# A change to a kernel

A Trainium2 kernel in Tile. Each change is traced through the code before it is run; then its result is given, and at the end why.

## The inputs

From the reference program:

~~~python
D_MODEL = 1024
BATCH = 1
SEQ = 512
DEPTH = 1
N_META = 16
D_FF = 2816
EPS = 1e-6
FOURIER_GROUPS = 8
FOURIER_GROUP_DIM = 64
D_FOURIER = FOURIER_GROUPS * FOURIER_GROUP_DIM
D_SCONV = 512
SCONV_WIDTH = 3
DN_HEADS = 4
DN_HEAD_DIM = 128
D_DN = DN_HEADS * DN_HEAD_DIM
DN_CONV_WIDTH = 3
CHUNK = 64
N_BRANCH = 3
PROJ_SIZES = (D_FOURIER, 3 * D_SCONV, 3 * D_DN, D_DN, 2 * DN_HEADS, 2 * DN_HEADS, N_BRANCH * D_MODEL)
D_IN_PROJ = D_FOURIER + 3 * D_SCONV + 3 * D_DN + D_DN + 4 * DN_HEADS + N_BRANCH * D_MODEL
kernel_name = "hybrid_fourier_shortconv_gdn_encoder"
_drawn_inputs = setup_inputs
def setup_inputs(seed: int = 0) -> dict:
    key = jax.random.key(seed)
    ks = jax.random.split(key, 20)
    f32 = jnp.float32
    def dense(k, shape, fan_in):
        return jax.random.normal(k, shape, f32) * fan_in ** -0.5
    x = jax.random.normal(ks[0], (BATCH, SEQ, D_MODEL), f32)
    meta_tokens = jax.random.normal(ks[1], (N_META, D_MODEL), f32)
    norm_gains = 1.0 + 0.05 * jax.random.normal(ks[2], (DEPTH, 6, D_MODEL), f32)
    ffn1_wi = dense(ks[3], (DEPTH, D_MODEL, 2 * D_FF), D_MODEL)
    ffn1_wo = dense(ks[4], (DEPTH, D_FF, D_MODEL), D_FF)
    ffn2_wi = dense(ks[5], (DEPTH, D_MODEL, 2 * D_FF), D_MODEL)
    ffn2_wo = dense(ks[6], (DEPTH, D_FF, D_MODEL), D_FF)
    w_in = dense(ks[7], (DEPTH, D_MODEL, D_IN_PROJ), D_MODEL)
    sconv_w = dense(ks[8], (DEPTH, SCONV_WIDTH, D_SCONV), SCONV_WIDTH)
    dn_conv_w = dense(ks[9], (DEPTH, DN_CONV_WIDTH, 3 * D_DN), DN_CONV_WIDTH)
    dn_A_log = jnp.log(jax.random.uniform(ks[10], (DEPTH, 2, DN_HEADS), f32, 1.0, 16.0))
    dt = jnp.exp(jax.random.uniform(ks[11], (DEPTH, 2, DN_HEADS), f32,
                                    math.log(1e-3), math.log(1e-1)))
    dn_dt_bias = dt + jnp.log(-jnp.expm1(-dt))
    dn_norm = 1.0 + 0.05 * jax.random.normal(ks[12], (DEPTH, DN_HEAD_DIM), f32)
    w_fourier = dense(ks[13], (DEPTH, D_FOURIER, D_MODEL), D_FOURIER)
    w_sconv_out = dense(ks[14], (DEPTH, D_SCONV, D_MODEL), D_SCONV)
    w_dn_out = dense(ks[15], (DEPTH, D_DN, D_MODEL), D_DN)
    w_out = dense(ks[16], (DEPTH, D_MODEL, D_MODEL), D_MODEL)
    return {"x": x, "meta_tokens": meta_tokens, "norm_gains": norm_gains,
            "ffn1_wi": ffn1_wi, "ffn1_wo": ffn1_wo, "ffn2_wi": ffn2_wi, "ffn2_wo": ffn2_wo,
            "w_in": w_in, "sconv_w": sconv_w, "dn_conv_w": dn_conv_w, "dn_A_log": dn_A_log,
            "dn_dt_bias": dn_dt_bias, "dn_norm": dn_norm, "w_fourier": w_fourier,
            "w_sconv_out": w_sconv_out, "w_dn_out": w_dn_out, "w_out": w_out}
def setup_inputs(seed=0):
    import zlib
    import numpy as np
    out = dict(_drawn_inputs(seed))
    spreads = {}
    factors = {'dn_norm': 3.975}
    for name, (base, spread) in spreads.items():
        noise = np.random.default_rng([zlib.crc32(name.encode()), seed]).standard_normal(out[name].shape)
        drawn = base * np.exp(spread * noise) if base else spread * noise
        out[name] = __import__('jax').numpy.asarray(drawn.astype(out[name].dtype))
    for name, factor in factors.items():
        out[name] = (out[name] * factor).astype(out[name].dtype)
    return out
~~~

## The kernel

This version passes the check below. Parts that the changes do not touch are left out, as marked.

~~~python
import math
from contextlib import ExitStack
import numpy as np
import concourse.bass as bass
import concourse.tile as tile
from concourse import bass_utils, mybir
F32 = mybir.dt.float32
F32R = mybir.dt.float32r
I32 = mybir.dt.int32
AF = mybir.ActivationFunctionType
ALU = mybir.AluOpType
PSUM = bass.MemoryType.PSUM
DRAM = bass.MemoryType.DRAM
P = 128
NM = 16
S = 512
L = S + NM
D = 1024
FF = 2816
KD = D // P
KF = FF // P
HN = L // 2
NH = 4
EPS = 1e-6
# ... lines 25 to 31 stand in the diff
AB = 3.0
KB = 5
SB0 = 4
SB1 = 5
FIN = 10.0
FV = 4.0
KN = 13.0
SC = 1.8
# ... lines 40 to 47 left out
NFOLD = L // 2 + 1
# ... lines 49 to 57 left out
def constants():
    c = np.zeros((P, NCONST), np.float32)
    def put(n, a):
        o, w = _C[n]
        c[:, o:o + w] = a
    i = np.arange(P)
    same = (i[:, None] // 64) == (i[None, :] // 64)
    put("triF", same & (i[:, None] <= i[None, :]))
    put("triB", same & (i[:, None] >= i[None, :]))
    put("bones", same)
    put("sel0", (i[:, None] < 64) & np.ones((1, P), bool))
    put("sel1", (i[:, None] >= 64) & np.ones((1, P), bool))
    q = np.arange(64)
    put("i64", (i[:, None] % 64) == q[None, :])
    put("mF", np.where((i[:, None] % 64) <= q[None, :], 0.0, -1e30))
    put("mB", np.where((i[:, None] % 64) >= q[None, :], 0.0, -1e30))
    put("mrow", (i < NM)[:, None])
    put("epsc", np.full((P, 1), EPS))
    ang = 2 * np.pi * (np.outer(q, q) % 64) / 64
    sc = 1.0 / math.sqrt(L * 64)
    for n, f in (("c64", np.cos(ang)), ("s64", np.sin(ang))):
# ... lines 79 to 81 left out
        put(n, b)
    n = np.arange(3 * P)
    k = np.arange(NTAB)
    a2 = 2 * np.pi * (np.outer(n, k) % L) / L
# ... lines 86 to 88 left out
class Cols:
    def __init__(self, a, m, b, joined):
        self.u = slice(a, b)
        self.halves = (slice(a, m), slice(m, b))
        self.joined = joined
ALLC = Cols(0, HN, L, False)
NEAR = Cols(NM - 4, HN + 6, L, False)
REAL = Cols(NM, NM + S // 2, L, True)
class Out:
    def __init__(self, full, half):
        self.full, self.half = full, half
# ... lines 100 to 102 left out
    def matmul(self, out, lhsT, rhs, **kw):
        n = 1
        for d in rhs.shape[1:]:
            n *= d
        m = 1
        for d in lhsT.shape[1:]:
            m *= d
        if rhs.dtype == F32R:
            self.at += max(0.107, n / 2400 + 0.0025)
        else:
            self.at += 4 * max(0.0535 * m / P, n / 2400)
        return self.e.matmul(out, lhsT, rhs, **kw)
    def transpose(self, *a):
        self.at += 0.109
        return self.e.transpose(*a)
class K:
    def __init__(self, tc, A, ctx):
        self.tc, self.nc, self.A = tc, tc.nc, A
        self.n = 0
        self.sides = []
# ... lines 123 to 128 stand in the diff
        self.pb = e(tc.tile_pool(name="pb", bufs=4, space=PSUM))
        self.pd = e(tc.tile_pool(name="pd", bufs=4, space=PSUM))
    def uid(self, s):
        self.n += 1
        return f"{s}_{self.n}"
    def t(self, pool, tag, shape, dt=F32, bufs=None):
        kw = {} if bufs is None else {"bufs": bufs}
        return pool.tile(shape, dt, tag=tag, name=self.uid(tag), **kw)
    def big(self):
        return self.t(self.pb, "pb", [P, 512])
    def dnp(self):
        return self.t(self.pd, "pd", [P, 512])
# ... lines 141 to 143 left out
    def xtile(self, dt=F32R):
        return self.t(self.xp, "x", [P, KD, L], dt, 2)
    def htile(self):
        return self.t(self.xp, "h", [P, KD, L])
    def ytile(self, shape=None, dt=F32):
        return self.t(self.xp, "y", shape or [P, KD, HN], dt, 2)
    def small(self):
        return self.t(self.tp, "s", [P, HN], F32, 2)
    def side(self, gen, wait):
        self.sides.append([self.T.at + wait, gen])
    def tick(self):
        for s in list(self.sides):
            if s[0] <= self.T.at:
                w = next(s[1], None)
                if w is None:
                    self.sides.remove(s)
                else:
                    s[0] = self.T.at + w
    def drain_to(self, name):
        while any(g.__name__ == name for _, g in self.sides):
            self.T.at = max(self.T.at, min(s[0] for s in self.sides))
            self.tick()
    def drain(self):
# ... lines 167 to 178 stand in the diff
        return h, l
    def split(self, h, l, src):
        self.nc.scalar.copy(h, src)
        self.nc.vector.tensor_tensor(l, src, h.bitcast(F32), op=ALU.subtract)
    def mm(self, views, w, x, wk, xk, start, stop):
        (h, l), (xh, xl) = w, x
        for i, (a, b) in enumerate(((h, xh), (h, xl), (l, xh))):
            for p, c in views:
                self.T.matmul(p, a[:, wk], b[:, xk, c], start=start and i == 0, stop=stop and i == 2)
    def outs(self, C, new=None):
        new = new or self.big
        if C.joined:
            b = new()
            w = S // 2
            return Out([(b, C.u)], [(b[:, i * w:(i + 1) * w], C.halves[i]) for i in range(2)])
        v = [(new()[:, :c.stop - c.start], c) for c in C.halves]
        return Out(v, v)
    def unit(self, src, x, C, nk=KD, new=None):
        w, o = self.load(src, nk), self.outs(C, new)
        for k in range(nk):
            if k:
                self.tick()
            self.mm(o.full, w, x, k, k, k == 0, k == nk - 1)
        return o
    def stat(self, parts):
        nc, T = self.nc, self.T
# ... lines 205 to 208 left out
        b = self.dnp()
        for i, (acc, _) in enumerate(parts):
            for j in range(n):
                T.matmul(b[:q, i * n + j:i * n + j + 1], acc[:, j * q:(j + 1) * q], self.ones[:, :1], start=True, stop=True)
# ... lines 213 to 215 left out
        for i, (_, dst) in enumerate(parts):
            b = self.dnp()
# ... lines 218 to 220 left out
            nc.scalar.copy(dst, b[:, :w])
    def root(self, ps, dst):
        self.nc.scalar.activation(dst, ps, AF.Sqrt, bias=self.eps[:ps.shape[0]])
        self.nc.vector.reciprocal(dst, dst)
    def xstat(self, C, hT, rx):
        V, ACT = self.nc.vector, self.nc.scalar
        W = C.halves[0].stop - C.halves[0].start
        parts = []
        for c in C.halves:
            acc = self.t(self.tp, "acc", [P, HN], F32, 2)[:, :W]
            ACT.activation(acc, hT[:, 0, c], AF.Square)
            for k in range(1, KD):
                sq = self.t(self.tp, "sx", [P, HN], F32, 2)[:, :W]
                ACT.activation(sq, hT[:, k, c], AF.Square)
                V.tensor_tensor(acc, acc, sq, op=ALU.add)
            parts.append((acc, rx[:, c]))
        def gen():
            for acc, dst in parts:
                ps = self.dnp()[:, :W]
                self.T.matmul(ps, self.ones, acc, start=True, stop=True)
                self.root(ps, dst)
            yield 0.0
        self.side(gen(), XW)
    def start_y(self, C):
        W = C.halves[0].stop - C.halves[0].start
        y = [self.ytile() for _ in range(2)]
        acc = [self.t(self.tp, "acc", [P, HN], F32, 2)[:, :W] for _ in range(2)]
        return y, acc
    def evict_y(self, ya, m, ps, gain=None, table=KD - 2, more=False):
        y, acc = ya
        ACT, V = self.nc.scalar, self.nc.vector
        for i, p in ps:
            w = acc[i].shape[1]
            if more:
                V.tensor_tensor(y[i][:, m, :w], y[i][:, m, :w], p, op=ALU.add)
                p = y[i][:, m, :w]
            elif gain is None:
                ACT.copy(y[i][:, m, :w], p)
            else:
                ACT.activation(y[i][:, m, :w], p, AF.Copy, scale=self.gains[:, gain, m:m + 1])
            if m == 0:
                ACT.activation(acc[i], p, AF.Square)
            else:
                sq = self.t(self.tp, "sy", [P, HN], F32, 1)[:, :w]
                ACT.activation(sq, p, AF.Square)
                V.tensor_tensor(acc[i], acc[i], sq, op=ALU.add)
            if more and gain is not None:
                ACT.activation(p, p, AF.Copy, scale=self.gains[:, gain, m:m + 1])
        if m == table:
            ACT.activation(self.junk, acc[0][:, :1], AF.Sqrt)
    def part(self, tile, x, c, w, ahead=None):
        m, flat = tile
        p = self.big()[:, :w]
        for i, (wt, a, b) in enumerate(flat):
            if ahead:
                ahead()
            self.mm([(p, c)], wt, x, a, b, i == 0, i == len(flat) - 1)
        return p
    def start(self, xT, gpre, srcs):
        nc, T, C = self.nc, self.T, ALLC
        V, ACT = nc.vector, nc.scalar
        hT = self.htile()
        x = (self.xtile(), self.xtile())
        self.rx = rx = self.t(self.tp, "rx", [P, L])
        ys = [self.ytile() for _ in range(2)]
        ws = [(ys[i // 2][:, :, (i % 2) * P:(i % 2 + 1) * P], self.t(self.wp, "wh", [P, KD, P], F32R),
               self.t(self.wp, "wl", [P, KD, P], F32R)) for i in range(len(srcs))]
        pieces = [slice(0, 1), slice(1, 2), slice(2, 4), slice(4, 6), slice(6, 8)]
        with self.tc.high_priority():
            for n, q in enumerate(pieces):
                nc.sync.dma_start(hT[:, q], xT[:, q])
                nc.sync.dma_start(ws[0][0][:, q], srcs[0][:, q])
                if n == 0:
                    nc.sync.dma_start(self.gains, self.A["gains"])
                for src, (st, _, _) in zip(srcs[1:], ws[1:]):
                    nc.sync.dma_start(st[:, q], src[:, q])
            for q in pieces:
                for i, (st, h, l) in enumerate(ws):
                    ACT.copy(h[:, q], st[:, q])
                    V.tensor_tensor(l[:, q], st[:, q], h[:, q].bitcast(F32), op=ALU.subtract)
                    if i == 0:
                        for k in range(q.start, q.stop):
                            g = self.gains[:, gpre, k:k + 1]
                            ACT.activation(x[0][:, k], hT[:, k], AF.Copy, scale=g)
                            V.scalar_tensor_tensor(x[1][:, k], hT[:, k], g, x[0][:, k].bitcast(F32),
                                                   op0=ALU.mult, op1=ALU.subtract)
        nc.sync.dma_start(self.ident, self.A["ident"])
        warm = self.dnp()
        for _ in range(WARM):
            T.matmul(warm[:, :P], self.ones, self.ones, start=True, stop=True)
        os = [self.outs(C), self.outs(C), self.outs(C, self.dnp)]
        order = [(j, k) for k in range(KB) for j in range(3)] + [(j, k) for j in range(3) for k in range(KB, KD)]
        for j, k in order:
# ... lines 314 to 320 stand in the diff
        r = self.t(self.tp, "r", [P, L])
        x = (self.xtile(), self.xtile())
        self.rx = rx = self.t(self.tp, "rx", [P, L])
        def step(i, k):
            c = C.halves[i]
            t = self.small()[:, :W]
# ... lines 327 to 332 stand in the diff
                                   op0=ALU.mult, op1=ALU.subtract)
        tiles, tx, tc, more = tail()
        for t in tiles:
            self.evict_y(ya, t[0], [(0, self.part(t, tx, tc[0], W))], table=tiles[0][0] - 1, more=more)
        post = [self.stat([(ya[1][i], r[:, C.halves[i]])]) for i in range(2)]
        def early():
            for _ in range(5):
                yield
            next(post[0])
            for _ in range(4):
                yield
            next(post[0], None)
# ... lines 345 to 347 left out
        for t in tiles:
            self.evict_y(ya, t[0], [(1, self.part(t, tx, tc[1], W, lambda: next(e, None)))], table=-1, more=more)
        for k in range(3, KD):
            step(0, k)
        switch()
        ws = [self.load(a) for a in nxt]
        os = [self.outs(C), self.outs(C), self.outs(C, self.dnp)]
        LAG = 2
        for i in range(KD + LAG):
            if i in (SB0, SB1):
                next(post[1], None)
            for j in range(3):
                k = i - (LAG if j == 2 else 0)
                if 0 <= k < KD:
                    self.mm(os[j].half[:1], ws[j], x, k, k, k == 0, k == KD - 1)
        for k in range(KD):
            step(1, k)
            for j in range(3):
                self.mm(os[j].half[1:], ws[j], x, k, k, k == 0, k == KD - 1)
        self.xstat(C, hT, rx)
        return x, os
    def finish(self, hT, ya, tail, out):
        nc, T = self.nc, self.T
        V, ACT = nc.vector, nc.scalar
        W = S // 2
        cA, cB = REAL.halves
        y, acc = ya
        tiles, tx, tc, more = tail()
# ... lines 376 to 378 left out
        r = self.t(self.tp, "r", [P, L])
        rt = self.t(self.tp, "rt", [P, 8])
        two = lambda a: a.rearrange("p k l -> p (k l)")[:, :2 * D].rearrange("p (t f) -> p t f", t=2)
        hB, oB = two(self.xtile(F32)), two(self.xtile(F32))
        ident = self.ident
        yT = []
        for t in tiles:
            self.evict_y(ya, t[0], [(0, self.part(t, tx, tc[0], W))], 5, -1, more)
        bs = []
        def early():
            for _ in range(5):
                yield
            st = self.stat([(acc[0], r[:, cA])])
            next(st)
            for _ in range(4):
                yield
            next(st, None)
            for k in range(KD):
                t = self.small()
                V.tensor_tensor(t[:, :W], y[0][:, k, :W], r[:, cA], op=ALU.mult)
                V.tensor_tensor(hT[:, k, cA], hT[:, k, cA], t[:, :W], op=ALU.add)
                (nc.sync if k % 2 else nc.scalar).dma_start(outA[:, k], hT[:, k, cA])
            for _ in range(2):
                yield
            for t in range(2):
                for f in range(2):
                    b = self.big()
                    for i in range(4):
                        T.transpose(b[:, i * P:(i + 1) * P],
                                    hT[:, 4 * f + i, cB.start + t * P:cB.start + (t + 1) * P], ident)
                        if i % 2:
                            yield
                    ACT.copy(hB[:, t, f * 512:(f + 1) * 512], b)
            bs.extend(self.big() for _ in range(2))
            yT.extend([self.dnp() for _ in range(2)] for _ in range(2))
# ... lines 414 to 418 left out
            for t in range(2):
                T.matmul(bs[t][:, :1], acc[1][:, t * P:(t + 1) * P], self.ones[:, :1], start=True, stop=False)
        e = early()
        for t in tiles[:-1]:
            self.evict_y(ya, t[0], [(1, self.part(t, tx, tc[1], W, lambda: next(e, None)))], 5, -1, more)
        p = self.part(tiles[-1], tx, tc[1], W, lambda: next(e, None))
        for _ in e:
# ... lines 426 to 428 left out
        V.tensor_tensor(z, z, p, op=ALU.add)
        ACT.activation(sq[:, :W], z, AF.Square)
        ACT.activation(z, z, AF.Copy, scale=self.gains[:, 5, last:last + 1])
# ... lines 432 to 436 left out
        for t in range(2):
            for f in range(2):
                c = slice(f * 512, (f + 1) * 512)
                V.scalar_tensor_tensor(oB[:, t, c], yT[t][f], rt[:, t:t + 1], hB[:, t, c], op0=ALU.mult, op1=ALU.add)
                (nc.sync if f else nc.scalar).dma_start(outB[:, t, c], oB[:, t, c])
    def scaled(self, dst, o, off=0):
        for p, c in o.full:
            self.nc.vector.tensor_tensor(dst[:, c.start + off:c.stop + off], p, self.rx[:, c], op=ALU.mult)
    def raw(self, dst, o, off=0):
        for p, c in o.full:
            self.nc.scalar.copy(dst[:, c.start + off:c.stop + off], p)
    def open_ffn(self):
        ctx = ExitStack()
# ... lines 450 to 490 stand in the diff
        return X, rest
    def pair_load(self, w1, w2):
        nc = self.nc
# ... lines 494 to 501 stand in the diff
            nc.sync.dma_start(fb[:, lo], w1[:, hi])
            nc.sync.dma_start(fc[:, hi], w2[:, hi])
            def put(f, a, b, w=KD, tag="w", pool=self.wp, bufs=None):
                h = self.t(pool, tag + "h", [P, w, P], F32R, bufs)
                l = self.t(pool, tag + "l", [P, w, P], F32R, bufs)
                self.split(h, l, f[:, :w])
                for n, q in ((a, lo), (b, hi)):
                    if n:
                        out[n] = (h[:, q], l[:, q])
            V.tensor_tensor(fa[:, hi], fa[:, lo], fd[:, hi], op=ALU.add)
            put(fa, 1, 5)
            V.tensor_tensor(fb[:, hi], fa[:, hi], fc[:, hi], op=ALU.add)
            put(fb, 2, 6)
            V.tensor_tensor(fc[:, lo], fd[:, hi], fc[:, hi], op=ALU.add)
            put(fc, 7, 3)
# ... lines 517 to 537 stand in the diff
            self.raw(t, o)
        o, o2, o3 = (self.unit(wi[i], x, C, new=n) for i, n in ((KF + 1, None), (2, None), (KF + 2, self.dnp)))
        self.drain()
# ... lines 541 to 564 stand in the diff
                for i, (p, q) in enumerate(((wh, xh), (wh, xl), (wl, xh))):
                    T.matmul(bank, p[:, k], q[:, k], start=start and k == 0 and i == 0, stop=k == 3 and i == 2,
# ... lines 567 to 664 stand in the diff
        mp = self.mp = ctx.enter_context(tc.tile_pool(name="mp", bufs=1))
        self.dr = ctx.enter_context(tc.tile_pool(name="dr", bufs=1, space=DRAM))
        self.dctx = ctx.enter_context(ExitStack())
        self.dp = self.dctx.enter_context(tc.tile_pool(name="dp", bufs=1))
        self.t3 = lambda: self.t(mp, "t3", [P, 530], F32, 6)
        self.t2 = lambda: self.t(mp, "t2", [P, 512], F32, 4)
        self.const = self.t(mp, "const", [P, NCONST])
        nc.sync.dma_start(self.const, A["const"])
        self.convw = self.t(mp, "convw", [P, 16, 3])
        nc.sync.dma_start(self.convw, A["convw"])
        self.dnpar = self.t(mp, "dnpar", [P, 17])
        nc.sync.dma_start(self.dnpar, A["dnpar"])
        return ctx
    def mixer(self, pre, hT):
        nc, A = self.nc, self.A
        x, os = pre
        self.x = x
        self.keep = self.t(self.dr, "keep", [P, KD, S])
        nc.sync.dma_start(self.keep, hT[:, :, NM:])
        self.tab = self.t(self.mp, "tabz", [P, 2, 3, NTAB])
        nc.sync.dma_start(self.tab, A["tab"])
        partial = self.htile()[:, :, :S]
        self.beta = None
        self.ssq = self.t(self.mp, "ssq", [P, 4, 4])
        st = self.dn_new(0)
        raws = [self.t3() for _ in range(3)]
        for b, o in zip(raws, os):
            self.raw(b, o, 1)
        o = self.unit(A["wab"], x, ALLC)
        o2 = self.unit(A["win"][17], x, NEAR)
        o3 = self.unit(A["win"][24], x, ALLC, new=self.dnp)
# ... lines 696 to 698 left out
        self.scaled(q1, o2, 1)
        for b in raws:
            v = b[:, 1:L + 1]
            nc.vector.tensor_tensor(v, v, self.rx, op=ALU.mult)
        ks = [self.qkv(st, 1, j, self.act(0, 1, j, raws[j])) for j in range(2)]
        v0 = self.t3()
        self.scaled(v0, o3, 1)
        self.rx2 = self.t(self.tp, "r", [P, L])
        nc.vector.tensor_tensor(self.rx2, self.rx, self.rx, op=ALU.mult)
        def front():
            kn = self.knorm(st, ks)
            yield next(kn)
            next(kn, None)
# ... lines 712 to 717 left out
        sh, sl = self.ytile([P, 4, S], F32R), self.ytile([P, 4, S], F32R)
# ... lines 719 to 723 left out
        self.branch(1, A["wsc"], (sh, sl), partial, True)
        kk = [self.pre(1, 1, j) for j in range(2)]
        qq = [self.pre(1, 0, j) for j in range(2)]
        self.drain()
        st = self.dn_new(1)
        self.side(self.knorm(st, [self.qkv(st, 1, j, kk[j]) for j in range(2)]), 0.0)
# ... lines 730 to 734 left out
        fh, fl = self.ytile([P, 4, S], F32R), self.ytile([P, 4, S], F32R)
        for q in range(4):
            o = self.unit(A["win"][q], x, ALLC)
# ... lines 738 to 755 left out
        def ready():
# ... lines 757 to 760 left out
            mm = self.dctx.enter_context(self.tc.tile_pool(name="mm", bufs=1))
            return self.t(mm, "mh", [P, KD, S], F32R), self.t(mm, "ml", [P, KD, S], F32R)
        mh, ml = self.branch(2, A["wdn"], (dh, dl), partial, last=last, ready=ready)
        hT = self.htile()
        nc.sync.dma_start(hT[:, :, NM:], self.keep)
        ya = self.start_y(REAL)
        CS = Cols(0, S // 2, S, True)
        NT = 3
# ... lines 769 to 774 left out
        def tail():
            ws = [(m, self.load(A["wout"][m])) for m in range(KD - NT, KD)]
            return [(m, [(w, k, k) for k in range(KD)]) for m, w in ws], (mh, ml), CS.halves, False
        return hT, ya, tail
    def branch(self, n, w, v, partial, first=False, last=None, ready=None):
# ... lines 780 to 787 left out
        def value(m, g, out):
            wt, ps = self.load(w[m], 4), self.big()
# ... lines 790 to 852 left out
    def sconv(self, q, sh, sl):
        nc, A = self.nc, self.A
# ... lines 855 to 867 left out
        nc.vector.tensor_tensor(t, t, o.full[0][0], op=ALU.mult)
# ... lines 869 to 875 left out
    def ab(self, ab):
# ... lines 877 to 883 left out
        W = [P, 4, 2, 5]
# ... lines 885 to 890 left out
        for dst, o in ((beta, 0), (la, 8)):
            for r, ts in ((P, slice(0, 4)), (16, slice(4, 5))):
                for d in range(2):
                    src = pt[:r, 0:80].rearrange("p (t k) -> p k t", t=5)[:, o + 4 * d:o + 4 * d + 4, ts]
# ... lines 895 to 898 left out
        V, ACT = nc.vector, nc.scalar
        V.tensor_tensor(la, la, b8(8), op=ALU.add)
# ... lines 901 to 903 left out
        ACT.activation(be, be, AF.Exp, scale=-1.0)
        V.tensor_scalar(f(beta), f(beta), 1.0, None, op0=ALU.add)
        V.reciprocal(f(beta), f(beta))
        V.tensor_scalar(f(s), f(e), 2.0, None, op0=ALU.add)
        V.reciprocal(f(s), f(s))
        V.tensor_tensor(f(s), f(s), f(e), op=ALU.mult)
        V.tensor_tensor(f(s2), f(s), f(s), op=ALU.mult)
        NT = 8
# ... lines 912 to 914 left out
        V.scalar_tensor_tensor(f(pl), f(pl), 1.0, f(s), op0=ALU.add, op1=ALU.mult)
        V.tensor_scalar(f(la), f(la), 0.0, None, op0=ALU.max)
        g = new("g")
        V.scalar_tensor_tensor(f(g), f(pl), 2.0, f(la), op0=ALU.mult, op1=ALU.add)
# ... lines 919 to 926 left out
        gc = new("gc")
# ... lines 928 to 931 left out
        gl = self.t(mp, "gl", [P, 2, 4, 2, 5])
# ... lines 933 to 936 left out
        self.beta, self.gc, self.eg, self.neg_eg, self.ekl, self.gl = beta, gc, eg, neg_eg, ekl, gl
# ... lines 938 to 945 left out
    def pre(self, r, kind, j):
# ... lines 947 to 957 left out
    def qkv(self, st, kind, j, u):
        nc = self.nc
        V, ACT, T = nc.vector, nc.scalar, self.T
# ... lines 961 to 992 left out
    def knorm(self, st, ks):
        nc = self.nc
        V, ACT, T = nc.vector, nc.scalar, self.T
# ... lines 996 to 1031 left out
    def rsqrt(self, dst, src, scale=1.0):
        V = self.nc.vector
        x, t = (self.t(self.mp, "rs", [P, 10], F32, 4)[:, :src.shape[1]] for _ in range(2))
        V.tensor_scalar(x, src, scale, EPS, op0=ALU.mult, op1=ALU.add)
        i = dst.bitcast(I32)
        V.tensor_scalar(i, x.bitcast(I32), 1, None, op0=ALU.logical_shift_right)
        V.tensor_scalar(i, i, -1.0, float(0x5f3759df), op0=ALU.mult, op1=ALU.add)
        for _ in range(3):
# ... lines 1040 to 1042 left out
    def dn_core(self, st, slack):
# ... lines 1044 to 1046 left out
        V, ACT, T = nc.vector, nc.scalar, self.T
# ... lines 1048 to 1050 left out
        beta, gc, eg, neg_eg, ekl = (m4(a) for a in (self.beta, self.gc, self.eg, self.neg_eg, self.ekl))
        gl = self.gl[:, :, hs].rearrange("p a h d t -> p a (h d) t")
        B4 = [P, 4, 4, 64]
        b4 = lambda a: a[:, :, 0:4, None].to_broadcast(B4)
# ... lines 1055 to 1077 left out
        V.tensor_tensor(A_, E, b4(beta), op=ALU.mult)
# ... lines 1079 to 1096 left out
        G = [P, 16, 32]
# ... lines 1098 to 1178 left out
        b, b2 = self.dnp(), self.dnp()
# ... lines 1180 to 1198 left out
        for s in range(8):
# ... lines 1200 to 1224 left out
            for j, d, hd, c, t, hf, X, Y, has in info:
                T.matmul(b[X, hd * P:(hd + 1) * P], Z[X, hd, t], vt[X, hd] if has else vn[X, j, t], start=True, stop=True)
            v1 = self.t(dp, "vp", [P, 4, P], F32, 2)
            for j, d, hd, c, t, hf, X, Y, has in info:
                ACT.activation(v1[X, hd], b[X, hd * P:(hd + 1) * P], AF.Copy, scale=beta[X, hd, t:t + 1])
            yield SC
            b = self.dnp()
            if s < 7:
                bS = [self.dnp(), self.dnp()]
                for j, d, hd, c, t, hf, X, Y, has in info:
                    T.matmul(bS[d][:, j * P:(j + 1) * P], kd[X, (s // 2) % 2, hd], v1[X, hd], start=True, stop=True)
            for j, d, hd, c, t, hf, X, Y, has in info:
                T.matmul(b[X, hd * P:(hd + 1) * P], at[X, hd, t], v1[X, hd], start=True, stop=True)
            if s < 7:
                for j, d, hd, c, t, hf, X, Y, has in info:
                    if has:
                        V.scalar_tensor_tensor(Sst[:, hd], Sst[:, hd], gl[:, hf, hd, t:t + 1], bS[d][:, j * P:(j + 1) * P],
                                               op0=ALU.mult, op1=ALU.add)
                    else:
                        V.tensor_copy(Sst[:, hd], bS[d][:, j * P:(j + 1) * P])
            for j, d, hd, c, t, hf, X, Y, has in info:
                o = b[X, hd * P:(hd + 1) * P]
                if has or not first:
                    V.tensor_tensor(O[X, j, t], O[X, j, t], o, op=ALU.add)
                else:
                    ACT.copy(O[X, j, t], o)
# ... lines 1251 to 1254 left out
    def dn_finish(self, r, sz):
        nc = self.nc
        V, ACT, T = nc.vector, nc.scalar, self.T
# ... lines 1258 to 1267 left out
        V.tensor_tensor(ss, ss, rq, op=ALU.mult)
        V.tensor_tensor(ss, ss, rq, op=ALU.mult)
        ro = self.t(self.mp, "rq", [P, 2, 4], F32, 2)
        self.rsqrt(f(ro), f(ss), 1.0 / P)
        V.tensor_tensor(ro, ro, rq, op=ALU.mult)
# ... lines 1273 to 1275 left out
        for j in range(2):
            b = self.dnp()
# ... lines 1278 to 1282 left out
def body(tc, A):
    nc = tc.nc
    with ExitStack() as ctx:
        k = K(tc, A, ctx)
        ctx.enter_context(tc.manual_schedule(engines={mybir.EngineType.PE}))
        k.dn_out = {}
        k.gains = k.t(k.cp, "gains", [P, 6, KD])
        k.ones = k.t(k.cp, "ones", [P, P])
        nc.vector.memset(k.ones, 1.0 / D)
        k.ident = k.t(k.cp, "ident", [P, P])
        k.junk = k.t(k.cp, "junk", [P, 1])
        k.eps = k.t(k.cp, "eps", [P, 1])
        nc.vector.memset(k.eps, EPS)
        pools = k.open_ffn()
        wi, wo = A["wi1"], A["wo1"]
# ... lines 1298 to 1304 stand in the diff
            pools = k.open_mixer()
        pre = k.edge(ALLC, hT, ya, 1, 2, tail, to_mixer, [A["win"][20], A["win"][21], A["win"][16]])
        hT, ya, tail = k.mixer(pre, hT)
        def to_ffn():
            nonlocal pools
# ... lines 1310 to 1317 stand in the diff
    k, m = w.shape
    return np.ascontiguousarray(w.reshape(k // P, P, m // P, P).transpose(2, 1, 0, 3))
def prep(i):
    i = {k: np.asarray(v) for k, v in i.items()}
    h = np.concatenate([i["meta_tokens"], i["x"][0]], 0)
    w = i["w_in"][0]
    wab = np.zeros((D, P), np.float32)
    wab[:, :16] = w[:, 4096:4112]
# ... lines 1326 to 1328 left out
    return {
        "xT": np.ascontiguousarray(h.T.reshape(KD, P, L).transpose(1, 0, 2)),
        "gains": np.ascontiguousarray(i["norm_gains"][0].reshape(6, KD, P).transpose(2, 0, 1)),
# ... lines 1332 to 1337 left out
            [hd(i["dn_A_log"][0]), hd(i["dn_dt_bias"][0]), i["dn_norm"][0][:, None]], 1)),
        "wf": lay(i["w_fourier"][0]), "wsc": lay(i["w_sconv_out"][0]), "wdn": lay(i["w_dn_out"][0]),
        "wout": lay(i["w_out"][0]),
    }
def unlay(o):
    n = KD * S // 2
    a = o[:, :n].reshape(P, KD, S // 2).transpose(2, 1, 0).reshape(S // 2, D)
    b = o[:, n:].reshape(P, 2, D).transpose(1, 0, 2).reshape(S // 2, D)
# ... lines 1346 to 1352 stand in the diff
        args[name] = nc.dram_tensor(f"in_{name}", a.shape, mybir.dt.from_np(a.dtype), kind="ExternalInput").ap()
    args["out"] = nc.dram_tensor("out_0", OUT, F32, kind="ExternalOutput").ap()
    with tile.TileContext(nc) as tc:
        body(tc, args)
    r = bass_utils.run_bass_kernel_spmd(nc, [arrays], core_ids=[0])
    got = r.results[0]["out_0"]
    return unlay(got)
~~~

## The check

Each version is built for the chip and then run in the instruction-level simulator with its race detector on. The run must end, and the outputs must be finite and agree with the reference within bounds. A version can fail by a data race, a semaphore race, a deadlock, NaN or inf, wrong values, a read of memory that it has not written, or a refusal by the build. The simulator fills memory that was never written with NaN and refuses most reads of bytes that still belong to an earlier tile. Tile gives a tile its slot at its first write; tiles of one tag take their slots in the order in which the code first writes them, while other ready work may be reordered; a deadlock over slots is found when the kernel is built. The race detector takes semaphore waits and drains, with what follows from them, as order. Queue order serves between TensorE's matmuls and transposes, except in the row-tile case below; on another engine it does not order a compute instruction's write after an earlier compute instruction's read, whatever the distance. It also counts as data races, when nothing orders them, two engines on one PSUM bank and 32-partition quadrant, reads included; two matmuls from different row tiles of one tiling mode into one bank and quadrant; and two Pool instructions in which different Q7 cores both read or both write the same 16 partitions, the cores being counted from each operand's start partition. A wait on an engine's compute instruction covers its earlier compute instructions. Most reads of SBUF or PSUM bytes last written under another tensor's name are refused, padding included.

## Change 1, to the kernel above

~~~diff
--- before.py
+++ after.py
@@ -25,7 +25,11 @@
 OUT = (P, KD * S)
 WARM = 9
 AHEAD = 150
-AHEAD2 = 150
+AHEAD2 = 200
+URGENT = 450
+CHUNKS = (range(0, 4), range(4, 8), range(8, 12), range(12, 17), range(17, 22))
+NU = max(len(c) for c in CHUNKS)
+FIRST = 5
 XW = 5.0
 KW = 9.0
 QW = 12.0
@@ -123,6 +127,7 @@
         self.T = Tensor(tc.nc)
         e = ctx.enter_context
         self.cp = e(tc.tile_pool(name="cp", bufs=1))
+        self.cp2 = e(tc.tile_pool(name="cp2", bufs=1, space=DRAM))
         self.xp = e(tc.tile_pool(name="xp", bufs=1))
         self.wp = e(tc.tile_pool(name="wp", bufs=3))
         self.tp = e(tc.tile_pool(name="tp", bufs=1))
@@ -167,12 +172,15 @@
         while self.sides:
             self.T.at = max(self.T.at, min(s[0] for s in self.sides))
             self.tick()
-    def load(self, src, nk=KD):
+    def load(self, src, nk=KD, second=False):
         nc = self.nc
         with self.tc.high_priority(AHEAD):
             st = self.t(self.wp, "ws", [P, KD, P], F32, 2)
-            h = self.t(self.wp, "wh", [P, KD, P], F32R)
-            l = self.t(self.wp, "wl", [P, KD, P], F32R)
+            if second:
+                h, l = (self.t(self.gp, n, [P, NU, P], F32R, 2) for n in ("uh", "ul"))
+            else:
+                h = self.t(self.wp, "wh", [P, KD, P], F32R)
+                l = self.t(self.wp, "wl", [P, KD, P], F32R)
             nc.sync.dma_start(st[:, :nk], src)
             nc.scalar.copy(h[:, :nk], st[:, :nk])
             nc.vector.tensor_tensor(l[:, :nk], st[:, :nk], h[:, :nk].bitcast(F32), op=ALU.subtract)
@@ -314,7 +322,7 @@
             self.mm(os[j].full, ws[j][1:], x, k, k, k == 0, k == KD - 1)
         self.xstat(C, hT, rx)
         return hT, (x, os)
-    def edge(self, C, hT, ya, gpost, gpre, tail, switch, nxt):
+    def edge(self, C, hT, ya, gpost, gpre, tail, switch, nxt, keep=None):
         nc = self.nc
         V, ACT = nc.vector, nc.scalar
         W = C.halves[0].stop - C.halves[0].start
@@ -327,6 +335,8 @@
             V.scalar_tensor_tensor(t, ya[0][i][:, k, :W], self.gains[:, gpost, k:k + 1], r[:, c],
                                    op0=ALU.mult, op1=ALU.mult)
             V.tensor_tensor(hT[:, k, c], hT[:, k, c], t, op=ALU.add)
+            if keep is not None:
+                nc.scalar.dma_start(keep[:, k, i * W:(i + 1) * W], hT[:, k, c])
             g = self.gains[:, gpre, k:k + 1]
             ACT.activation(x[0][:, k, c], hT[:, k, c], AF.Copy, scale=g)
             V.scalar_tensor_tensor(x[1][:, k, c], hT[:, k, c], g, x[0][:, k, c].bitcast(F32),
@@ -450,41 +460,32 @@
         self.gp = ctx.enter_context(self.tc.tile_pool(name=self.uid("gp"), bufs=1))
         return ctx
     def ev(self):
-        return self.t(self.gp, "ev", [P, 2, L], F32, 3)
+        return self.t(self.gp, "ev", [P, 2, L], F32, 2)
     def seven(self, hT, C, gpre):
-        nc = self.nc
-        V, ACT = nc.vector, nc.scalar
+        V, ACT = self.nc.vector, self.nc.scalar
         W = C.halves[0].stop - C.halves[0].start
-        xn = [self.ytile() for _ in range(2)]
         for k in range(KD):
-            for i, c in enumerate(C.halves):
-                V.scalar_tensor_tensor(xn[i][:, k, :W], hT[:, k, c], self.gains[:, gpre, k:k + 1], self.rx[:, c],
-                                       op0=ALU.mult, op1=ALU.mult)
-        A11, A12 = xn[0][:, 0:4, :W], xn[0][:, 4:8, :W]
-        A21, A22 = xn[1][:, 0:4, :W], xn[1][:, 4:8, :W]
+            V.scalar_tensor_tensor(hT[:, k, C.u], hT[:, k, C.u], self.gains[:, gpre, k:k + 1], self.rx[:, C.u],
+                                   op0=ALU.mult, op1=ALU.mult)
+        (A11, A12), (A21, A22) = ((hT[:, 0:4, c], hT[:, 4:8, c]) for c in C.halves)
         h3, l3 = (self.t(self.gp, n, [P, 3, 4, HN], F32R) for n in ("h3", "l3"))
-        stage = lambda: self.ev().rearrange("p a c -> p (a c)").rearrange("p (k c) -> p k c", k=4)[:, :, :W]
+        s = self.ev().rearrange("p a c -> p (a c)").rearrange("p (k c) -> p k c", k=4)[:, :, :W]
         X = {}
         def put(n, h, l, src):
             self.split(h, l, src)
             X[n] = (h, l)
         put(1, h3[:, 0, :, :W], l3[:, 0, :, :W], A11)
-        s5 = stage()
-        V.tensor_tensor(s5, A21, A22, op=ALU.subtract)
-        put(5, h3[:, 1, :, :W], l3[:, 1, :, :W], s5)
+        V.tensor_tensor(s, A21, A22, op=ALU.subtract)
+        put(5, h3[:, 1, :, :W], l3[:, 1, :, :W], s)
         put(2, h3[:, 2, :, :W], l3[:, 2, :, :W], A12)
+        V.scalar_tensor_tensor(s, s, -1.0, A11, op0=ALU.mult, op1=ALU.subtract)
+        V.tensor_tensor(A21, A11, A21, op=ALU.add)
+        V.scalar_tensor_tensor(A12, A12, -1.0, s, op0=ALU.mult, op1=ALU.subtract)
         def rest():
             h4, l4 = (self.xtile().rearrange("p a c -> p (a c)").rearrange("p (b k c) -> p b k c", b=4, k=4)[..., :W]
                       for _ in range(2))
-            s6 = stage()
-            V.scalar_tensor_tensor(s6, s5, -1.0, A11, op0=ALU.mult, op1=ALU.subtract)
-            put(6, h4[:, 0], l4[:, 0], s6)
-            s7 = stage()
-            V.tensor_tensor(s7, A11, A21, op=ALU.add)
-            put(7, h4[:, 1], l4[:, 1], s7)
-            s3 = stage()
-            V.scalar_tensor_tensor(s3, A12, -1.0, s6, op0=ALU.mult, op1=ALU.subtract)
-            put(3, h4[:, 2], l4[:, 2], s3)
+            for i, (n, a) in enumerate(((6, s), (7, A21), (3, A12))):
+                put(n, h4[:, i], l4[:, i], a)
             ACT.mul(h4[:, 3], A22, -1.0)
             V.scalar_tensor_tensor(l4[:, 3], A22, -1.0, h4[:, 3].bitcast(F32), op0=ALU.mult, op1=ALU.subtract)
             X[4] = (h4[:, 3], l4[:, 3])
@@ -494,8 +495,7 @@
         V = nc.vector
         out = {}
         with self.tc.high_priority(AHEAD2):
-            fa, fb, fc = (self.t(self.gp, "wf", [P, KD, P], F32, 4) for _ in range(3))
-            fd = self.t(self.wp, "ws", [P, KD, P], F32, 2)
+            fa, fb, fc, fd = (self.t(self.gp, "wf", [P, KD, P], F32, 4) for _ in range(4))
             lo, hi = slice(0, 4), slice(4, 8)
             nc.sync.dma_start(fa[:, lo], w1[:, lo])
             nc.sync.dma_start(fd[:, hi], w2[:, lo])
@@ -517,21 +517,23 @@
             V.tensor_tensor(fd[:, lo], fb[:, hi], fb[:, lo], op=ALU.add)
             put(fd, 4, None, 4, "w4", self.gp, 1)
         return out
-    def ffn(self, pre, wi, wo, C, hT, gpre, gain=None):
+    def ffn(self, pre, wi, wo, C, hT, gpre, again, gain=None):
         nc = self.nc
         V, ACT, T = nc.vector, nc.scalar, self.T
         x, os = pre
         u = C.u
         W = C.halves[0].stop - C.halves[0].start
-        chunks = [range(0, 6), range(6, 14), range(14, KF)]
-        def gtiles():
-            return tuple(self.t(self.gp, n, [P, KD, L], F32R) for n in ("gh", "gl"))
-        def pair(g, m, a, b):
+        G = {}
+        urgent = lambda: self.tc.high_priority(URGENT)
+        def pair(m, a, b):
+            ci = next(i for i, c in enumerate(CHUNKS) if m in c)
+            if ci not in G:
+                G[ci] = tuple(self.t(self.gp, n, [P, NU, L], F32R, 2) for n in ("gh", "gl"))
+            g, j = G[ci], m - CHUNKS[ci].start
             V.tensor_tensor(a, a, b, op=ALU.mult)
-            self.split(g[0][:, m, u], g[1][:, m, u], a)
+            self.split(g[0][:, j, u], g[1][:, j, u], a)
         def silu(a):
             ACT.activation(a[:, u], a[:, u], AF.Silu)
-        g = gtiles()
         e0, e1 = self.ev(), self.ev()
         a, b, a1, b1 = e0[:, 0], e0[:, 1], e1[:, 0], e1[:, 1]
         for t, o in zip((a, b, a1), os):
@@ -541,24 +543,73 @@
         for t in (a, b):
             V.tensor_tensor(t[:, u], t[:, u], self.rx[:, u], op=ALU.mult)
         silu(a)
-        pair(g, 0, a[:, u], b[:, u])
+        pair(0, a[:, u], b[:, u])
         V.tensor_tensor(a1[:, u], a1[:, u], self.rx[:, u], op=ALU.mult)
         silu(a1)
         self.scaled(b1, o)
-        pair(g, 1, a1[:, u], b1[:, u])
+        pair(1, a1[:, u], b1[:, u])
         e = self.ev()
         self.scaled(e[:, 0], o2)
         silu(e[:, 0])
         self.scaled(e[:, 1], o3)
-        pair(g, 2, e[:, 0, u], e[:, 1, u])
+        pair(2, e[:, 0, u], e[:, 1, u])
+        e = self.ev()
+        o, o2 = self.unit(wi[3], x, C), self.unit(wi[KF + 3], x, C)
+        with urgent():
+            self.scaled(e[:, 0], o)
+            silu(e[:, 0])
+            self.scaled(e[:, 1], o2)
+            pair(3, e[:, 0, u], e[:, 1, u])
         X, rest = self.seven(hT, C, gpre)
-        e = self.ev()
-        self.scaled(e[:, 0], self.unit(wi[3], x, C))
-        silu(e[:, 0])
-        self.scaled(e[:, 1], self.unit(wi[KF + 3], x, C))
-        pair(g, 3, e[:, 0, u], e[:, 1, u])
-        seeded = [self.dnp()[:, :W] for _ in range(3)]
-        seeds = [seeded[:2], seeded[2:]]
+        rest()
+        ya = self.start_y(C)
+        later = []
+        def second(ci, m, w):
+            n = len(CHUNKS[ci])
+            final = ci == len(CHUNKS) - 1
+            o = self.outs(C)
+            def ks(r):
+                for k in r:
+                    self.mm(o.full, w, G[ci], k, k, k == 0, k == n - 1)
+            def evict():
+                ps = [(i, p) for i, (p, _) in enumerate(o.half)]
+                with urgent():
+                    if final:
+                        return self.evict_y(ya, m, ps, gain, more=True)
+                    for i, p in ps:
+                        y = ya[0][i][:, m, :W]
+                        if ci:
+                            V.tensor_tensor(y, y, p, op=ALU.add)
+                        else:
+                            ACT.copy(y, p)
+            return ks, evict, n
+        def whole(ci, m, small=True):
+            ks, evict, n = second(ci, m, self.load(wo[m][:, CHUNKS[ci].start:CHUNKS[ci].stop], len(CHUNKS[ci]), small))
+            ks(range(n))
+            evict()
+        def between(a, b):
+            ks, evict, n = a()
+            ks(range(n - 1))
+            ks2, evict2, _ = b()
+            ks2(range(n - 1))
+            ks([n - 1])
+            evict()
+            ks2([n - 1])
+            evict2()
+        def get(ci, m, small=True):
+            return lambda: second(ci, m, self.load(wo[m][:, CHUNKS[ci].start:CHUNKS[ci].stop], len(CHUNKS[ci]), small))
+        between(get(0, 0), get(0, 1))
+        for m in range(2, FIRST):
+            whole(0, m)
+        later = [(0, m) for m in range(FIRST, KD)]
+        acc = 0.0
+        def slot(rate):
+            nonlocal acc
+            acc += rate
+            if acc >= 0.999 and later:
+                acc -= 1.0
+                whole(*later.pop(0))
+        bank0, *bank1, bank2 = (self.dnp()[:, :W] for _ in range(4))
         def product(n, st, bank, start):
             (wh, wl), (xh, xl) = st.w[n], X[n]
             for k in range(4):
@@ -567,98 +618,89 @@
                              skip_group_check=True)
         class Pair:
             pass
-        count = 0
-        def begin(m):
-            nonlocal count
+        def one(m):
             st = Pair()
             st.m, st.w = m, self.pair_load(wi[m], wi[KF + m])
-            if not count:
-                for s in seeded:
-                    T.matmul(s, st.w[1][0][:, 0], X[1][0][:, 0], start=True, stop=True)
-            st.b0, st.b1, st.b2 = self.big()[:, :W], seeds[0][count % 2], seeds[1][0]
-            count += 1
-            st.ev = self.ev()
-            product(1, st, st.b0, True)
-            ACT.copy(st.b1, st.b0)
+            if m == CHUNKS[1].start:
+                for b in (*bank1, bank2):
+                    T.matmul(b, st.w[1][0][:, 0], X[1][0][:, 0], start=True, stop=True)
+            st.b1 = bank1[m % 2]
+            product(1, st, bank0, True)
+            with urgent():
+                ACT.copy(st.b1, bank0)
             return st
         def five(st):
             b4 = self.big()[:, :W]
             product(5, st, b4, True)
             st.p5 = self.t(self.gp, "p5", [P, HN], F32, 2)[:, :W]
-            ACT.copy(st.p5, b4)
+            with urgent():
+                ACT.copy(st.p5, b4)
         def two(st):
-            product(2, st, st.b0, False)
-            ACT.activation(st.ev[:, 0, :W], st.b0, AF.Silu)
+            product(2, st, bank0, False)
+            st.ev = self.ev()
+            with urgent():
+                ACT.activation(st.ev[:, 0, :W], bank0, AF.Silu)
         def six(st):
             product(6, st, st.b1, False)
-            ACT.copy(st.b2, st.b1)
+            with urgent():
+                ACT.copy(bank2, st.b1)
         def seven(st):
-            product(7, st, st.b2, False)
-            V.tensor_tensor(st.ev[:, 1, W:2 * W], st.b2, st.p5, op=ALU.add)
+            product(7, st, bank2, False)
+            with urgent():
+                V.tensor_tensor(st.ev[:, 1, W:2 * W], bank2, st.p5, op=ALU.add)
             product(3, st, st.b1, False)
-            V.scalar_tensor_tensor(st.ev[:, 1, :W], st.b1, -1.0, st.p5, op0=ALU.mult, op1=ALU.subtract)
-        def four(st, g, m):
-            product(4, st, st.b2, False)
-            ACT.activation(st.ev[:, 0, W:2 * W], st.b2, AF.Silu, scale=-1.0)
-            pair(g, m, st.ev[:, 0, :2 * W], st.ev[:, 1, :2 * W])
-        ya = None
-        for ci, ms in enumerate(chunks):
-            final = ci == len(chunks) - 1
-            gc, k0, n = g, ms.start, len(ms)
-            def leave(st):
-                seven(st)
-                four(st, gc, st.m - k0)
-            st = None
-            for m in ms:
-                if m < 4:
-                    continue
-                nxt = begin(m)
+            with urgent():
+                V.scalar_tensor_tensor(st.ev[:, 1, :W], st.b1, -1.0, st.p5, op0=ALU.mult, op1=ALU.subtract)
+        def four(st):
+            product(4, st, bank2, False)
+            with urgent():
+                ACT.activation(st.ev[:, 0, W:2 * W], bank2, AF.Silu, scale=-1.0)
+                pair(st.m, st.ev[:, 0, :2 * W], st.ev[:, 1, :2 * W])
+        st = None
+        back = list(range(KD))
+        for ci in range(1, len(CHUNKS)):
+            n = len(CHUNKS[ci])
+            for m in CHUNKS[ci]:
+                if m == CHUNKS[ci].start + 1:
+                    while later:
+                        whole(*later.pop(0))
+                    acc = 0.0
+                    if ci > 1:
+                        later = [(ci - 1, i) for i in range(KD)]
+                    else:
+                        later = [(0, i) for i in range(FIRST, KD)]
+                rate = KD / (2.0 * n) if ci > 1 or m > CHUNKS[1].start else 0.0
+                nxt = one(m)
+                five(nxt)
+                slot(rate)
                 if st:
                     seven(st)
-                five(nxt)
+                slot(rate)
+                two(nxt)
                 if st:
-                    four(st, gc, st.m - k0)
-                two(nxt)
-                if m == 4:
-                    rest()
+                    four(st)
                 six(nxt)
                 st = nxt
-            if ya is None:
-                ya = self.start_y(C)
-            ahead = []
-            for m in range(KD - 3 if final else KD):
-                o, w = self.outs(C), self.load(wo[m][:, k0:k0 + n], n)
-                def ks(r, o=o, w=w):
-                    for k in r:
-                        self.mm(o.full, w, gc, k, k, k == 0, k == n - 1)
-                def evict(m=m, o=o):
-                    ps = [(i, p) for i, (p, _) in enumerate(o.half)]
-                    if final:
-                        return self.evict_y(ya, m, ps, gain, more=True)
-                    for i, p in ps:
-                        y = ya[0][i][:, m, :W]
-                        if ci:
-                            V.tensor_tensor(y, y, p, op=ALU.add)
-                        else:
-                            ACT.copy(y, p)
-                if m < 2:
-                    ks(range(n - 1))
-                    ahead.append((ks, evict))
-                    if m == 0:
-                        leave(st)
-                    else:
-                        for f, e in ahead:
-                            f([n - 1])
-                            e()
-                else:
-                    ks(range(n))
-                    evict()
-            if not final:
-                g = gtiles()
+                if ci == 2 and back:
+                    hT = self.htile()
+                if ci >= 2 and back:
+                    for k in back[:2]:
+                        nc.sync.dma_start(hT[:, k, u], again[:, k])
+                    back = back[2:]
+        slot(1.0)
+        seven(st)
+        while later:
+            whole(*later.pop(0))
+        four(st)
+        fin = len(CHUNKS) - 1
+        between(get(fin, 0, False), get(fin, 1, False))
+        for m in range(2, KD - 3):
+            whole(fin, m, False)
         def tail():
-            ws = [(m, self.load(wo[m][:, k0:k0 + n], n)) for m in range(KD - 3, KD)]
-            return [(m, [(w, k, k) for k in range(n)]) for m, w in ws], gc, C.halves, True
-        return ya, tail
+            c = CHUNKS[fin]
+            ws = [(m, self.load(wo[m][:, c.start:c.stop], len(c), m < KD - 1)) for m in range(KD - 3, KD)]
+            return [(m, [(w, k, k) for k in range(len(c))]) for m, w in ws], G[fin], C.halves, True
+        return hT, ya, tail
     def open_mixer(self):
         ctx = ExitStack()
         tc, nc, A = self.tc, self.nc, self.A
@@ -1298,7 +1340,7 @@
         hT, pre = k.start(A["xT"], 0, [wi[0], wi[KF], wi[1]])
         for g in (1, 5):
             nc.vector.tensor_scalar(k.gains[:, g], k.gains[:, g], 0.5, None, op0=ALU.mult)
-        ya, tail = k.ffn(pre, wi, wo, ALLC, hT, 0)
+        hT, ya, tail = k.ffn(pre, wi, wo, ALLC, hT, 0, A["xT"])
         def to_mixer():
             nonlocal pools
             pools.close()
@@ -1310,8 +1352,9 @@
             pools.close()
             pools = k.open_ffn()
         wi, wo = A["wi2"], A["wo2"]
-        pre = k.edge(REAL, hT, ya, 3, 4, tail, to_ffn, [wi[0], wi[KF], wi[1]])
-        ya, tail = k.ffn(pre, wi, wo, REAL, hT, 4, 5)
+        k.keep = k.t(k.cp2, "keep", [P, KD, S])
+        pre = k.edge(REAL, hT, ya, 3, 4, tail, to_ffn, [wi[0], wi[KF], wi[1]], k.keep)
+        hT, ya, tail = k.ffn(pre, wi, wo, REAL, hT, 4, k.keep, 5)
         k.finish(hT, ya, tail, A["out"])
         pools.close()
 def lay(w):
@@ -1346,7 +1389,7 @@
     return np.ascontiguousarray(np.concatenate([a, b], 0)[None])
 def kernel(**inputs):
     import concourse.bacc as _bacc
-    nc = _bacc.Bacc("TRN2", target_bir_lowering=False, num_devices=1)
+    nc = _bacc.Bacc("TRN2", target_bir_lowering=False, num_devices=1, dynamic_dma_scratch_size=1024)
     arrays, args = {}, {}
     for name, a in prep(inputs).items():
         arrays[f"in_{name}"] = a
~~~

### Trace

1. The hunks in order.
- Constants: `AHEAD2` 200, `URGENT`, `CHUNKS` of 4, 4, 4, 5, 5, `NU` = 5, `FIRST` = 5.
- New DRAM pool `cp2`.
- `load(second=True)`: tags "uh", "ul" in `gp`, [P,5,P], 2 bufs.
- `edge`: optional DMA of `hT[:, k, c]` into `keep`.
- `ev`: 3 bufs become 2.
- `seven`: normalises `hT` in place, one stage tile `s`, `A21` and `A12` overwritten.
- `pair_load`: `fd` joins tag "wf" (4 bufs).
- `ffn`: `G[ci]` on "gh"/"gl" with 2 bufs, a `later` list of wo products, four fixed "pd" banks, `hT` reloaded from `again`.
- `body`: passes `A["xT"]` and `k.keep`.
- `dynamic_dma_scratch_size=1024`.

2. Algebra in `seven`. Old: s5 = A21−A22, s6 = −s5−A11, s7 = A11+A21, s3 = −A12−s6. New: `s` = A21−A22 is split into product 5, then `s` becomes −s−A11 = s6. `A21` = A11+A21 comes after its read for s5. `A12` = −A12−s comes after `put(2, ..., A12)`. `A22` stays intact for product 4. Each overwrite is on a tile that Tile tracks, so it waits for the earlier reads of its bytes. The operands equal the old ones.

3. Slots of "ev" (2). `e0` and `e1` fill both. The third `e` waits for `pair(0)`, the fourth for `pair(1)`, and `s` for `pair(2)`, all earlier in program order. `rest()` now follows `seven` at once, so `s` is released before any `st.ev`. `st.ev` of m is taken in `two(m)`; that of m−2 was released in `four(m-2)` one trip earlier. Two slots suffice.

4. Slots of "x" (2). `h4`, `l4` in `rest()` take the slots of `x`. The last readers of `x` are the units for `wi[3]` and `wi[KF + 3]`, now placed before `seven`, so no TensorE instruction needed for that release stands behind a reader of `h4`.

5. Slots of "h" and the reload. The old `hT` is last read in `rest()`. At ci = 2, m = 8, `back` = [0..7]: `hT = self.htile()`, k = 0, 1 loaded, `back` = [2..7]. At m = 9 the test `if ci == 2 and back:` is true again. A second `htile()` is created and receives k = 2, 3. At m = 10 a third receives k = 4, 5. At m = 11 `back` = [6, 7] is still non-empty, so a fourth tile is created and receives only k = 6, 7. From m = 12 on `back` is empty. The tile returned by `return hT, ya, tail` is the fourth, with rows k = 0..5 never written under its name.

6. Do these four tiles deadlock? Each of the first three has only DMA writes and no reader, so it is released once its DMAs complete, and the next takes the one "h" slot. The build has no cycle here. The bytes of rows 0..5 then belong to tiles one to three.

7. First read of the fourth tile. `edge` calls `step(0, k)`, with `V.tensor_tensor(hT[:, k, c], hT[:, k, c], t, op=ALU.add)`. The printed loop `for k in range(3, KD): step(0, k)` reads k = 3, 4, 5, and `step(1, k)` reads all k. The lines that run k = 0..2 for half 0 are left out. In either case a row in 0..5 is read, last written under an earlier tile's name, and the check refuses such a read. This happens in the first `edge`, on every schedule.

8. Does something stop the build or run sooner? Slots of "gh"/"gl" (2): `G[0]` is written in `pair(0..3)`, `G[1]` first in `four(4)` during m = 5, `G[2]` first in `four(8)` during m = 9. At the top of m = 9, `while later` flushes what remains of chunk 0, so `G[0]` has no later reader. `G[3]` is first written in m = 13, after the flush of chunk 1 there; `G[4]` in m = 18, after chunk 2's flush. No slot waits on an instruction behind it.

9. The `later` list. Before the loop it is [(0,5),(0,6),(0,7)]. At m = 4 the rate is 0. At m = 5 the `while` runs those three, then the `else` branch sets the same three again. They are run a second time with rate 8/(2·4) = 1 (two in m = 5, one in m = 6). For ci = 0 `evict` is `ACT.copy(y, p)`, so the repeat writes the same values, and the adds of chunk 1 start only at m = 9. The result is unaffected.

10. Are the G tiles complete when read? Chunk 1 is listed at m = 9; `pair(7)` ran in `four` during m = 8. Chunk 2 is listed at m = 13 (`pair(11)` in m = 12), chunk 3 at m = 18 (`pair(16)` in m = 17). `four(st)` for m = 21 precedes `between(get(fin, 0...))`, and the chunk 3 flush precedes the final evictions. The order of y updates is 0, 1, 2, 3, final.

11. PSUM. The four "pd" tiles fill the pool: `bank0`, two `bank1`, `bank2`. In the first call the third side unit `o3` used `dnp` and was evicted before them. The Trainium skill, PSUM — Partial Sum Buffer, states that engine writes leave the written-bits alone and a matmul without the first flag adds where the bit is set. The seeding matmuls at m = 4 set the bits on `bank1` and `bank2` over W columns, and each tile has its own bank, so `start=True` on `bank0` clears no other. In "pb" (4): `between` holds 2+2 tiles with ALLC, exactly the pool; `five` plus `whole` needs 3. `bank2` for m: `six(m)` copies after `four(m-1)` in program order.

12. Weights. "uh"/"ul": `between` holds two loads, matching 2 bufs; `tail` asks `second` for m = 5, 6 and "wh" for m = 7, so two plus one. `tail()` runs before `switch()` closes `gp`. `pair_load` takes all four "wf" slots, and its inputs come from DMA alone, released by the splits and adds of the same call.

13. SBUF in `gp`, bytes per partition: gh/gl 2·2·5·528·4 = 42,240 against 33,792 before; uh/ul 10,240 new; ev falls by 4,224. Growth is 14,464. The smaller scratch returns 15,360 of the 16 KiB that the Trainium skill, SBUF — State Buffer, gives for the descriptor rings. The net is 896 bytes less than before. The full total cannot be formed from the printed lines. The printed DMAs use `nc.sync` and `nc.scalar`.

14. `keep`: W = 256, `step` writes both halves for all k, and `again[:, k]` [P,512] matches `hT[:, k, u]`. It matters only in the second `ffn`, which has the same reload pattern as step 5.

15. Weighing. Steps 8 to 13 show no slot cycle and no space excess, though unprinted lines leave a small chance of a build refusal. The fault of steps 5 and 7 is certain: the returned `hT` holds only k = 6, 7, and the first `edge` reads rows still owned by earlier "h" tiles. The forecast is a refused read of another tile's data.

Verdict before the run: it reads memory that it has not written, or goes out of bounds (chance of passing: 3 in 100).

### Result

The version read memory that it had not written, or went out of bounds.

~~~text
RuntimeError: Attempt to read data for sbuf tensor h_300_2295 (id: 239) accessed memory that's potentially conflicting with
  - h_220_1705 (line 141, 
~~~

## Trying a fix

Step 5 found it, and step 7 the read. The cut message's h_300 is likely the fourth tile, h_220 the first. The test `if ci == 2 and back:` sets it off. A repair must call `htile()` once, at m = 8, so that one tile receives all eight rows.

~~~diff
--- before.py
+++ after.py
@@ -682,5 +682,5 @@
                 six(nxt)
                 st = nxt
-                if ci == 2 and back:
+                if m == CHUNKS[2].start:
                     hT = self.htile()
                 if ci >= 2 and back:
~~~

`CHUNKS[2].start` is 8, so one tile is made there and the trips m = 8 to 11 load two rows each, eight in all, before `edge` or `finish` reads them. The tile takes the same single "h" slot, so space does not grow and no new slot wait arises. The run stopped in the first `edge`; the mixer, the second `ffn` and `keep` have not yet been exercised, and a fault there could still show. The build already accepted their slots, which favours a pass. Chance of passing: 88 in 100.

The patched version passed the check.

The pass confirms that one `htile()` call, at m = 8, closes the refused read, and that the mixer, the second `ffn` and `finish`, which the forecast held open, run clean; the patched version was not run on a chip. The one changed line cures the fault in both `ffn` calls. With it the reads of rows 0 to 5 are of the tile whose DMAs wrote them, and they wait for those DMAs. It gives up no part of the change. Testing `ci == 2 and len(back) == KD` would do the same.

## Why change 1 failed

The deciding rule is the check's own: most reads of bytes last written under another tensor's name are refused. Before the change `ffn` made no "h" tile, and the caller kept the `hT` whose rows were all written. The names in the message fit the first and the fourth tile: by the printed code, the first `ffn` makes 80 tiles after the first of these up to and including the fourth, and 300 less 220 is 80.

By the code, the one-buffer "h" tag likely puts the four tiles on the same bytes, with each DMA writing its own rows, so the data may be right on a chip. The earlier tiles have no reader tied to `edge` (not run).

The trace in hindsight. Steps 5 and 7 decided it and hold. Step 7 noted that the lines running k = 0..2 for half 0 are left out, and did not need them. Step 13 could not form the SBUF total; the result settles that doubt and the slot doubts of steps 3, 4, 6, 8, 11 and 12, since the kernel built and ran. Step 14's second instance, in the second `ffn`, is removed by the same line. The harmless repeat of chunk 0 in step 9 stays in the patched version, which passes with it.

To carry over. When a change allocates a tile inside a loop and fills it over several trips, run the allocation's condition for every trip and confirm that it fires once, so that the tile handed on is the one that received every row that is read later.
